# A change to a kernel

A Trainium2 kernel in raw Bass. Each change is traced through the code before it is run; then its result is given, and at the end why.

## The inputs

From the reference program:

~~~python
D_MODEL = 1024
BATCH = 1
SEQ = 1024
DEPTH = 2
CTX_LEN = 256
GRID_W = 64
EXPAND = 2
D_INNER = EXPAND * D_MODEL
D_A = D_INNER // 2
D_B = D_INNER - D_A
N_HEADS_A = 4
HEAD_DIM_A = D_A // N_HEADS_A
N_GROUPS_B = 4
GROUP_B = D_B // N_GROUPS_B
N_GROUPS_C = 4
GROUP_C = D_INNER // N_GROUPS_C
POOL_WINDOWS = (2, 4, 8, 16)
CONV_W = 3
CHUNK = 64
N_GATES = 4 * N_HEADS_A
W_IN_EVEN = 5 * D_A + 2 * D_B + N_GATES
W_IN_ODD = 2 * D_INNER
EPS = 1e-6
kernel_name = 'hybrid_mlstm_fourier_pool_dit'
f32 = jnp.float32
_drawn_inputs = setup_inputs
def setup_inputs(seed: int = 0) -> dict:
    key = jax.random.key(seed)
    ks = jax.random.split(key, 20)
    n_even = (DEPTH + 1) // 2
    n_odd = DEPTH // 2
    nrm = jax.random.normal
    x = nrm(ks[0], (BATCH, SEQ, D_MODEL), f32)
    c = nrm(ks[1], (BATCH, D_MODEL), f32)
    ctx = nrm(ks[2], (BATCH, CTX_LEN, D_MODEL), f32)
    c_ctx = nrm(ks[3], (D_MODEL,), f32)
    ada_w = nrm(ks[4], (DEPTH, D_MODEL, 3 * D_MODEL), f32) * (0.5 * D_MODEL ** -0.5)
    ada_b = 0.02 * nrm(ks[5], (DEPTH, 3 * D_MODEL), f32)
    norm_g = 1.0 + 0.1 * nrm(ks[6], (DEPTH, D_MODEL), f32)
    win_even = nrm(ks[7], (n_even, D_MODEL, W_IN_EVEN), f32) * (D_MODEL ** -0.5)
    i_bias = 0.1 * nrm(ks[8], (n_even, 2, N_HEADS_A), f32)
    f_bias = jnp.linspace(3.0, 6.0, N_HEADS_A, dtype=f32) + 0.1 * nrm(ks[9], (n_even, 2, N_HEADS_A), f32)
    gate_b_even = jnp.stack([i_bias[:, 0], f_bias[:, 0], i_bias[:, 1], f_bias[:, 1]], axis=1).reshape(n_even, N_GATES)
    conv_qk_even = nrm(ks[10], (n_even, CONV_W, 2 * D_A), f32) * (CONV_W ** -0.5)
    head_norm_even = 1.0 + 0.1 * nrm(ks[11], (n_even, D_A), f32)
    fourier_w_even = nrm(ks[12], (n_even, N_GROUPS_B, GROUP_B, GROUP_B), f32) * (GROUP_B ** -0.5)
    wout_even = nrm(ks[13], (n_even, D_INNER, D_MODEL), f32) * (D_INNER ** -0.5)
    win_odd = nrm(ks[14], (n_odd, D_MODEL, W_IN_ODD), f32) * (D_MODEL ** -0.5)
    pool_w_odd = nrm(ks[15], (n_odd, N_GROUPS_C, GROUP_C, GROUP_C), f32) * (GROUP_C ** -0.5)
    pool_scale_odd = 1.0 + 0.1 * nrm(ks[16], (n_odd, D_INNER), f32)
    wout_odd = nrm(ks[17], (n_odd, D_INNER, D_MODEL), f32) * (D_INNER ** -0.5)
    final_g = 1.0 + 0.1 * nrm(ks[18], (D_MODEL,), f32)
    return {'x': x, 'c': c, 'ctx': ctx, 'c_ctx': c_ctx, 'ada_w': ada_w, 'ada_b': ada_b, 'norm_g': norm_g,
            'win_even': win_even, 'gate_b_even': gate_b_even, 'conv_qk_even': conv_qk_even,
            'head_norm_even': head_norm_even, 'fourier_w_even': fourier_w_even, 'wout_even': wout_even,
            'win_odd': win_odd, 'pool_w_odd': pool_w_odd, 'pool_scale_odd': pool_scale_odd,
            'wout_odd': wout_odd, 'final_g': final_g}
def setup_inputs(seed=0):
    import zlib
    import numpy as np
    out = dict(_drawn_inputs(seed))
    spreads = {}
    factors = {'ctx': 4.536, 'c_ctx': 2.78, 'head_norm_even': 4.202, 'pool_scale_odd': 2.984}
    for name, (base, spread) in spreads.items():
        noise = np.random.default_rng([zlib.crc32(name.encode()), seed]).standard_normal(out[name].shape)
        drawn = base * np.exp(spread * noise) if base else spread * noise
        out[name] = __import__('jax').numpy.asarray(drawn.astype(out[name].dtype))
    for name, factor in factors.items():
        out[name] = (out[name] * factor).astype(out[name].dtype)
    return out
~~~

## The kernel

This version passes the check below. Parts that the changes do not touch are left out, as marked.

~~~python
from contextlib import ExitStack
import numpy as np
import concourse.bass as bass
from concourse import mybir
F32 = mybir.dt.float32
F32R = mybir.dt.float32r
ALU = mybir.AluOpType
ACT = mybir.ActivationFunctionType
P = 128
D = 1024
KB = D // P
T = 1024
TC = 256
HALF = 512
HEADS = 4
DH = 256
# ... lines 17 to 22 left out
NCC, NCX = TC // CHUNK, T // CHUNK
NCH = NCC + NCX
BIG = 1e30
RADIX = 4
TF = T // RADIX
# ... lines 28 to 30 left out
ADA_CREDIT = 2
CREDIT = 8
STEP_CREDIT = 96
class Steps:
    def __init__(self, sem, base, names, times=1):
        self.sem, self.base, self.names, self.times = sem, base, list(names), times
# ... lines 37 to 39 left out
    def at(self, name, i=0):
        return self.base + i * len(self.names) + self.index[name] + 1
    @property
    def end(self):
        return self.base + self.times * len(self.names)
    def done(self, ins, name):
        assert self.names[self.next % len(self.names)] == name, (name, self.names[self.next % len(self.names)])
        self.next += 1
        ins.then_inc(self.sem, 1)
# ... lines 49 to 52 left out
def program(nc, x, c, ctx_in, c_ctx, ada_w, ada_b, norm_g, win_even, gate_b, conv_qk, head_norm, fourier_w,
# ... lines 54 to 56 left out
    with stack:
        def sem(name):
            return stack.enter_context(nc.semaphore(name))
        cursor = [-(-nc.sbuf_base // 64) * 64]
        def at(name, shape, dt, offset):
            return nc.alloc_sbuf_tensor_at(name, shape, dt, offset=offset)
        def size(shape):
            return -(-int(np.prod(shape[1:])) * 4 // 32) * 32
        def fixed(name, shape, dt=F32):
            t = at(name, shape, dt, cursor[0])
            cursor[0] += size(shape)
            return t
        class Region:
            def __init__(self, start):
                self.at = start
            def __call__(self, name, shape, dt=F32):
                t = at(name, shape, dt, self.at)
                self.at += size(shape)
                assert self.at <= nc.sbuf_usable_end, (name, self.at)
                return t
        ident = fixed("ident", [P, P])
        ones = fixed("ones", [P, P])
        mask = fixed("mask", [P, 2, CHUNK])
# ... lines 80 to 92 stand in the diff
        resid = fixed("resid", [P, KB, T])
        arena = cursor[0]
        ADA_B, NORM_G, FINAL_G, HEAD_G, POOL_S, C_VEC, CONV = 0, 48, 64, 72, 80, 96, P
        r = Region(arena)
        hc_hi = r("hc_hi", [P, KB, TC], F32R)
# ... lines 98 to 128 stand in the diff
        k_t = r("k_t", [P, 2, TC + T])
        k_tok = r("k_tok", [P, NCH, DH])
        v_tok = r("v_tok", [P, NCH, DH + 1])
        cst = r("cst", [P, 2, 2, DH + 1])
        gg = r.at
# ... lines 134 to 141 left out
        dn = r("dn", [P, 2, 4])
# ... lines 143 to 187 left out
        ps = [stack.enter_context(nc.psum_tensor(f"ps{i}", [P, 2, HALF], F32)) for i in range(4)]
        g_dram = nc.dram_tensor("g_scratch", [8, TC + T], F32)
        s_dram = nc.dram_tensor("s_scratch", [8, 2 * NCH], F32)
        w_landed = [sem("w_landed0"), sem("w_landed1")]
        w_high = sem("w_high")
        w_ready = sem("w_ready")
        unit_done = sem("unit_done")
        unit_out = sem("unit_out")
# ... lines 196 to 207 stand in the diff
        c_gbc = sem("c_gbc")
        c_four = sem("c_four")
        c_fw = sem("c_fw")
        c_inv = sem("c_inv")
        c_out = [sem("c_out0"), sem("c_out1")]
        DIRS = (0, 1)
        pos = {"pe": STEP_CREDIT, "act": STEP_CREDIT, "dve": STEP_CREDIT}
        sems = {"pe": pe_step, "act": act_step, "dve": dve_step}
# ... lines 216 to 222 left out
        NT = T // P
        st_vec = stage({"pe": ["vecT"], "act": ["silu_c"], "dve": ["vec"]})
        st_tok = stage({"pe": ["t0", "t1"], "act": ["c0", "c1"]}, NT // 2)
        st_tokc = stage({"pe": ["t0", "t1"], "act": ["c0", "c1"]})
        st_gain = stage({"dve": ["gain"]})
        def norm_stage(parts, last=False):
# ... lines 229 to 240 left out
                        v.append(f"lo{n}{k - 1}")
                if not last:
                    v.append(f"lo{n}{KB - 1}")
            return stage({"pe": ["sum0"] + [f"s{n}{k}" for n in range(1, parts) for k in range(KB)],
                          "act": a, "dve": v})
# ... lines 246 to 252 stand in the diff
            head_act.append(f"silu_{n}")
        for n in ("k", "v"):
            head_pe += [f"{n}T0", f"{n}T1"]
            head_dve += [f"{n}tok0", f"{n}tok1"]
        SEQ = [(j, d) for j in range(NCH) for d in DIRS]
# ... lines 258 to 299 left out
        we = win_even[0].rearrange("(k p) m -> p k m", p=P)
# ... lines 301 to 310 left out
        def accumulate(act, u, ev, layer, SD, i, last=1):
            for m in range(KB):
                act.wait_ge(unit_done, u + m + 1 + CREDIT)
                act.wait_ge(dve_step, SD.at(f"acc{m - 2}" if m >= 2 else f"z{m}" if m < last else f"z{m}b", i))
                act.activation(ev[m % 2][:], ps[m % 2][:].rearrange("p a b -> p (a b)"), ACT.Identity,
                               scale=mod[:, layer, 16 + m, 0:1], bias=zero[:]).then_inc(unit_out, 1)
        def gather(dve, dst, i):
            for n, bank in enumerate((ps[2][:, 1, :], ps[3][:, 0, :], ps[3][:, 1, :])):
                cnt = min(4, NCH - 4 * n)
                ins = dve.tensor_copy(dst[:, 4 * n:4 * n + cnt, i * P:(i + 1) * P],
# ... lines 321 to 328 left out
        def _(sp):
            sp.dma_start(ident[:], tab_ident).then_inc(c_const, 16)
            sp.dma_start(mask[:], tab_mask).then_inc(c_const, 16)
            sp.wait_ge(rows_clear, 1)
            rows = lambda a: a.rearrange("(k p) -> k p", p=P)
            for t, a0, n, src in ((0, ADA_B, 48, ada_b.rearrange("l (k p) -> (l k) p", p=P)),
# ... lines 335 to 339 left out
                sp.dma_start(vrow[a0:a0 + n, t, :], src).then_inc(c_vec, 16)
            def ada(lay, i):
                for j in range(2):
                    sp.wait_ge(ada_used, 6 * lay + 2 * i + j - 1 + ADA_CREDIT)
                    sp.dma_start(ada_buf[j][:], ada_v[:, lay, :, bass.ds(2 * i + j, 1), :].rearrange(
                        "p k b m -> p k (b m)")).then_inc(c_ada[j], 16)
            def tokens(i):
# ... lines 347 to 369 stand in the diff
            with sp.Fori(0, HEADS) as h:
                b = h * len(HEAD_UNITS)
                for n, part in enumerate((0, 1, 2, 3, 4)):
                    for i in range(2):
                        load(b + 2 * n + i, i, we[:, :, bass.ds(h * DH + part * D + i * P, P)], KB)
                for i in range(2):
                    load(b + 10 + i, i, woe[:, bass.ds(2 * h, 2), i * 512:(i + 1) * 512], 2)
            with sp.Fori(0, GROUPS) as g:
                b = g * len(FOUR_UNITS) + B_FOUR
                for n, part in enumerate((5, 6)):
                    for i in range(2):
                        load(b + 2 * n + i, i, we[:, :, bass.ds(g * DH + part * D + i * P, P)], KB)
                    if n == 0:
                        sp.wait_ge(pe_step, st_four["pe"].at("cf", g - 1))
# ... lines 384 to 397 left out
            for i in range(NT // 2):
                for j in range(2):
                    sp.wait_ge(act_step, st_end["act"].at(f"c{j}", i))
                    sp.dma_start(out[0, (2 * i + j) * P:(2 * i + j + 1) * P, :], o_tok[j][:]).then_inc(c_out[j], 16)
            for j in range(2):
                sp.wait_ge(c_out[j], 16 * (NT // 2))
        @block.gpsimd
        def _(pool):
            pool.memset(ones[:], 1.0).then_inc(act_step, STEP_CREDIT)
# ... lines 407 to 413 stand in the diff
                ubase, bbase = base
                per, nb = sum(units), len(units)
                for j in range(nb):
                    before = sum(units[:j - 1]) if j >= 1 else -units[-1]
                    s = j % 2
                    pool.wait_ge(w_landed[s], 16 * (i * (nb // 2) + (bbase + j) // 2 + 1))
                    pool.wait_ge(unit_done, i * per + ubase + before + CREDIT)
                    pool.tensor_tensor(w_hi[s][:], w_raw[s][:], zero[:].to_broadcast([P, D]), ALU.add
                                       ).then_inc(w_high, 1)
# ... lines 423 to 428 stand in the diff
                split((U_FOUR, B_FOUR), i, FOUR_UNITS)
            with pool.Fori(0, GROUPS) as i:
                split((U_POOL, B_POOL), i, POOL_UNITS)
        @block.tensor
        def _(pe):
            def three(dst, ah, al, bh, bl, start, stop):
                pe.matmul(dst, ah, bh, start=start, stop=False)
                pe.matmul(dst, ah, bl, start=False, stop=False)
                return pe.matmul(dst, al, bh, start=False, stop=stop)
# ... lines 438 to 441 left out
            def token_tile(st, i, j, landed):
                pe.wait_ge(c_tok[j], landed)
                pe.wait_ge(act_step, st["act"].at(f"c{j}", i - 1) if st is st_tok
                           else st_tok["act"].at(f"c{j}", NT // 2 - 1))
                for k in range(KB):
# ... lines 447 to 470 stand in the diff
                    if n == 0:
                        pe.wait_ge(dve_step, st["dve"].at(f"add{KB - 1}"))
                        st["pe"].done(pe.matmul(bank, ones[:], total[:, 0:width], start=True, stop=True), "sum0")
                    else:
                        for k in range(KB):
                            pe.wait_ge(act_step, st["act"].at(f"sq{n}{k}"))
                            st["pe"].done(pe.matmul(bank, ones[:], sq[k % 2][:, 0:width],
# ... lines 478 to 500 stand in the diff
            def begin(b):
                pe.wait_ge(w_ready, b + 1 + CREDIT)
            def unit(s, u, lhs, rhs, ks, ready=None, after_half=None):
                pe.wait_ge(unit_out, u - 1 + CREDIT)
                bank = ps[s]
                for half in range(2):
                    if ready:
                        pe.wait_ge(dve_step, ready[half])
# ... lines 509 to 517 left out
            pe.wait_ge(dve_step, st_gate["dve"].end)
            with pe.Fori(0, HEADS) as h:
                b, u = h * len(HEAD_UNITS), h * HU
                SA, SD, SP_ = st_head["act"], st_head["dve"], st_head["pe"]
                def project(n, context=None, after_half=None):
                    begin(b + n)
                    if context is not None:
                        pe.wait_ge(ctx_out, h * 4 + context + 1)
# ... lines 526 to 535 left out
                def turn(src, name):
                    for ch in range(NCH):
                        col = ch * P
                        bank = (ps[2][:, 1, :], ps[3][:, 0, :], ps[3][:, 1, :])[col // HALF]
                        m = pe.transpose(bank[:, col % HALF:col % HALF + P], src[:, ch * P:(ch + 1) * P], ident[:])
                    SP_.done(m, name)
                def second_keys(_):
                    pe.wait_ge(act_step, SA.at("silu_k1", h))
                    pe.wait_ge(dve_step, SD.at("ktok0", h))
                    turn(k_t[:, 1, :], "kT1")
                pe.wait_ge(act_step, SA.at("silu_k0", h))
                turn(k_t[:, 0, :], "kT0")
                project(5, 3, after_half=second_keys)
                pe.wait_ge(ctx_out, h * 4 + 4)
# ... lines 550 to 552 left out
                pe.wait_ge(ctx_out, h * 4 + 5)
# ... lines 554 to 568 left out
                for s, (j, d) in enumerate(SEQ):
# ... lines 570 to 579 left out
                    if j < NCH - 1:
                        pe.wait_ge(act_step, SA.at(f"kw{j}{d}", h))
# ... lines 582 to 587 left out
                for i in range(2):
                    pe.wait_ge(dve_step, SD.at(f"h{NCH - 1}1", h))
# ... lines 590 to 596 left out
                for i in range(2):
                    pe.wait_ge(act_step, SA.at(f"sq{i}", h))
# ... lines 599 to 609 left out
            with pe.Fori(0, GROUPS) as g:
# ... lines 611 to 628 left out
                for n, (arr, tb) in enumerate(((0, 0), (0, 1), (2, 0), (2, 1), (3, 0), (1, 0), (3, 1), (1, 1))):
                    bank = ps[2 + (n % 4) // 2][:, n % 2, :]
# ... lines 631 to 636 left out
                for i in range(2):
                    pe.wait_ge(dve_step, SD.at("V7", g))
                    for rr in range(RADIX):
                        dst = ps[2 + i][:, rr // 2, (rr % 2) * TF:(rr % 2 + 1) * TF]
# ... lines 641 to 683 left out
        def _(act):
            def flat(bank):
                return bank[:].rearrange("p a b -> p (a b)")
# ... lines 687 to 699 left out
            def norm(st, parts, sq, t_, rs):
                last = parts[0][4] is None
                def square(n, k):
                    src, t0, width = parts[n][:3]
                    if n == 0 and k >= 2:
                        act.wait_ge(dve_step, st["dve"].at(f"add{max(k - 2, 1)}"))
                    elif n and k >= 2:
                        act.wait_ge(pe_step, st["pe"].at(f"s{n}{k - 2}"))
                    elif n > 1:
                        act.wait_ge(pe_step, st["pe"].at(f"s{n - 1}{KB - 2 + k}"))
                    elif n:
                        act.wait_ge(dve_step, st["dve"].at(f"add{KB - 1}"))
                    st["act"].done(act.activation(sq[k % 2][:, 0:width], src[:, k, t0:t0 + width], ACT.Square),
                                   f"sq{n}{k}")
                def root(n):
                    act.wait_ge(pe_step, st["pe"].at(f"s{n}{KB - 1}" if n else "sum0"))
                    if n:
                        act.wait_ge(dve_step, st["dve"].at(f"t{n - 1}{KB - 1}"))
                    width = parts[n][2]
                    st["act"].done(act.activation(rs[:, 0:width], ps[2 + n // 2][:, n % 2, 0:width], ACT.Sqrt,
                                                  scale=1.0 / D, bias=eps[:]), f"std{n}")
                for k in range(KB):
                    square(0, k)
                root(0)
                for n, (src, t0, width, shift, hi) in enumerate(parts):
                    for k in range(KB):
                        if not last:
                            act.wait_ge(dve_step, st["dve"].at(f"t{n}{k}"))
                            st["act"].done(act.activation(hi[:, k, t0:t0 + width], t_[(n * KB + k) % 3][:, 0:width],
                                                          ACT.Identity, bias=shift(k)), f"hi{n}{k}")
                        if n + 1 < len(parts):
                            square(n + 1, k)
                    if n + 1 < len(parts):
                        root(n + 1)
# ... lines 734 to 738 left out
            SG = st_gate
# ... lines 740 to 770 left out
            with act.Fori(0, HEADS) as h:
# ... lines 772 to 777 left out
                for n, name in enumerate(("q0", "q1", "k0", "k1", "v0", "v1")):
# ... lines 779 to 791 left out
                    if name[0] == "q":
                        ins = act.activation(q_t[:, i, :], cv[:, TC:TC + T], ACT.Silu)
                    else:
                        ins = act.activation(k_t[:, i, :], cv[:], ACT.Silu)
# ... lines 796 to 799 left out
                for s, (j, d) in enumerate(SEQ):
                    if j < NCH - 1:
                        if j > 0:
                            act.wait_ge(pe_step, SPE.at(f"U{j - 1}{d}", h))
# ... lines 804 to 815 left out
                for i in range(2):
                    act.wait_ge(unit_done, u + 7 + i + CREDIT)
                    if i == 0:
                        act.wait_ge(act_step, SA.at(f"I{NCH - 1}1", h))
                    act.activation(ev_a[i][:], flat(ps[i]), ACT.Sigmoid).then_inc(unit_out, 1)
# ... lines 821 to 824 left out
                act.activation(ev_a[0][:], flat(ps[0]), ACT.Silu).then_inc(unit_out, 1)
                act.wait_ge(pe_step, SPE.at("hsum", h))
# ... lines 827 to 829 left out
            act.wait_ge(dve_step, st_head["dve"].end)
# ... lines 831 to 834 left out
            with act.Fori(0, GROUPS) as g:
                u = g * FU + U_FOUR
                SA, SD, SPE = st_four["act"], st_four["dve"], st_four["pe"]
                for i in range(2):
                    act.wait_ge(unit_done, u + 1 + i + CREDIT)
                    act.copy(u_f[:, i, :], flat(ps[i])).then_inc(unit_out, 1)
                act.wait_ge(pe_step, SPE.at("cf", g))
# ... lines 842 to 844 left out
                act.activation(ev_f[0][:], flat(ps[0]), ACT.Silu).then_inc(unit_out, 1)
                for i in range(2):
                    act.wait_ge(pe_step, SPE.at(f"Y{i}", g))
# ... lines 848 to 851 left out
            act.wait_ge(dve_step, st_four["dve"].end)
            norm(st_n1, [(resid, n * HALF, HALF, lambda k: mod[:, 1, k, 0:1], h_hi) for n in range(2)],
                 m_sq, m_t, m_rs)
            act.wait_ge(dve_step, st_n1["dve"].end)
            with act.Fori(0, GROUPS) as g:
# ... lines 857 to 861 left out
                act.drain()
                for m in range(4):
                    act.wait_ge(unit_done, u + 1 + m + CREDIT)
                    act.copy(u_p[:, m, :], flat(ps[m % 2])).then_inc(unit_out, 1)
# ... lines 866 to 868 left out
                def gate(m):
                    act.wait_ge(unit_done, u + 5 + m + CREDIT)
                    act.activation(ev_p[m][:], flat(ps[m % 2]), ACT.Silu).then_inc(unit_out, 1)
# ... lines 872 to 880 left out
                for m in range(3):
# ... lines 882 to 884 left out
                    act.activation(u_p[:, m, :], flat(ps[m % 2]), ACT.Identity, scale=p_scale[:, m:m + 1],
                                   bias=zero[:]).then_inc(unit_out, 1)
# ... lines 887 to 889 left out
                act.wait_ge(pe_step, st_pool["pe"].at("half", g))
# ... lines 891 to 895 left out
                act.activation(u_p[:, 3, b], ps[1][:, 1, :], ACT.Identity, scale=p_scale[:, 3:4],
                               bias=zero[:]).then_inc(unit_out, 1)
# ... lines 898 to 901 left out
            act.wait_ge(dve_step, st_pool["dve"].end)
            norm(st_n2, [(resid, n * HALF, HALF, None, None) for n in range(2)], m_sq, m_t, m_rs)
            for i in range(NT // 2):
                for j in range(2):
                    act.wait_ge(pe_step, st_end["pe"].at(f"t{j}", i))
                    if i:
                        act.wait_ge(c_out[j], 16 * i)
                    st_end["act"].done(act.copy(o_tok[j][:], flat(ps[2 + j])), f"c{j}")
        @block.vector
# ... lines 911 to 923 stand in the diff
                                                vec[:, NORM_G + 8 * lay:NORM_G + 8 * lay + 8], ALU.add, ALU.mult)
            modulate(0, 6 + ADA_CREDIT)
# ... lines 926 to 938 stand in the diff
                    dve.drain()
                    def low(k):
                        dve.wait_ge(act_step, st["act"].at(f"hi{n}{k}"))
                        st["dve"].done(dve.scalar_tensor_tensor(lo[:, k, t0:t0 + width],
                                                                t_[(n * KB + k) % 3][:, 0:width],
                                                                shift(k), hi[:, k, t0:t0 + width].bitcast(F32),
                                                                ALU.add, ALU.subtract), f"lo{n}{k}")
                    for k in range(KB):
                        cell = src[:, k, t0:t0 + width]
                        turn = n * KB + k
                        if hi is not None and turn >= 3:
                            dve.wait_ge(dve_step, st["dve"].at(f"lo{(turn - 3) // KB}{(turn - 3) % KB}"))
                        st["dve"].done(dve.scalar_tensor_tensor(cell if hi is None else t_[turn % 3][:, 0:width], cell,
                                                                gain_col(k), rs[:, 0:width], ALU.mult, ALU.mult),
                                       f"t{n}{k}")
                        if k >= 1 and hi is not None:
# ... lines 955 to 967 stand in the diff
                dve.wait_ge(act_step, SA.at("yh0", i))
                SD.done(dve.tensor_tensor(yl[:, 0, :], y[:, 0, :], yh[:, 0, :].bitcast(F32), ALU.subtract), "yl0")
                for x, half in (("a", slice(0, HALF)), ("b", slice(HALF, T))):
                    if x == "a":
                        dve.wait_ge(act_step, SA.at("silu_a", i))
                    else:
                        dve.wait_ge(unit_out, silu + 1 + CREDIT)
                    SD.done(gated(1, half), f"z1{x}")
                    dve.wait_ge(act_step, SA.at(f"yh1{x}", i))
# ... lines 977 to 1002 stand in the diff
            dve.memset(g_d[:], 0.0)
            dve.memset(g_small[:], 0.0)
            dve.drain()
            dve.memset(g_s[:, ::CHUNK], 0.0)
            dve.wait_ge(act_step, SG["act"].at("ln"))
            dve.scalar_tensor_tensor(g_f[:], g_f[:], 0.0, g_e[:], ALU.min, ALU.subtract)
            dve.drain()
            dve.tensor_tensor_scan(g_b[:], g_s[:], g_f[:], 0.0, ALU.mult, ALU.add)
            dve.drain()
            dve.tensor_tensor(g_i[:], g_i[:], g_b[:], ALU.subtract)
# ... lines 1013 to 1018 stand in the diff
                dve.tensor_copy(dst[32:64, 0:TC], src[32:64, 0:TC][:, ::-1])
                return dve.tensor_copy(dst[32:64, TC:TC + T], src[32:64, TC:TC + T][:, ::-1])
            ch = lambda a: a[:].rearrange("p (c t) -> p c t", t=CHUNK)
            SG["dve"].done(natural(g_nat, g_i), "g_nat")
            dve.tensor_tensor(g_small[:, 0, 1:NCH], g_g[:, CHUNK - 1:TC + T - CHUNK:CHUNK],
                              g_b[:, CHUNK - 1:TC + T - CHUNK:CHUNK], ALU.add)
            dve.tensor_copy(g_small[:, 2, :], g_g[:, CHUNK - 1::CHUNK])
            dve.drain()
# ... lines 1027 to 1031 left out
            dve.tensor_tensor(g_f[:], g_b[:], g_g[:], ALU.add)
            dve.drain()
            dve.wait_ge(act_step, SG["act"].at("w"))
            SG["dve"].done(natural(g_s, g_i), "w_nat")
            SG["dve"].done(natural(g_b, g_g), "e_in")
            dve.wait_ge(act_step, SG["act"].at("em"))
# ... lines 1038 to 1044 stand in the diff
                        cols[:, n, lo_:hi_, :].rearrange("p c (d r) -> p c d r", d=2),
# ... lines 1046 to 1052 stand in the diff
                u = h * HU
                SA, SD, SPE = st_head["act"], st_head["dve"], st_head["pe"]
                sc = float(DH) ** -0.5
                for d in DIRS:
                    dve.tensor_copy(h_cols[:, :, :, d:d + 1], cols[:, :, :, bass.ds(h + 4 * d, 1)])
                    dve.tensor_copy(h_sc[:, d:d + 1], chunk_sc[:, bass.ds(h + 4 * d, 1)])
                dve.memset(cb[:, 0:T + 2:T + 1], 0.0)
                dve.memset(cbc[:, 0:TC + 2:TC + 1], 0.0)
                for n, name in enumerate(("q0", "q1", "k0", "k1")):
                    if n == 0:
                        dve.drain()
                    wcol = lambda tap: vec[:, bass.ds(2 * h + (CONV + 16 * tap + 8 * (n // 2) + n % 2), 1)]
                    dve.wait_ge(unit_out, u + n + 1 + CREDIT)
                    if n:
                        dve.wait_ge(act_step, SA.at(f"silu_{('q0', 'q1', 'k0')[n - 1]}", h))
                    parts = [(cb, T, slice(TC, TC + T))]
# ... lines 1069 to 1072 left out
                    dve.drain()
                    for src, w, dst in parts:
                        dve.scalar_tensor_tensor(cv[:, dst], src[:, 1:w + 1], wcol(1), cv[:, dst], ALU.mult, ALU.add)
                    dve.drain()
                    for src, w, dst in parts:
                        ins = dve.scalar_tensor_tensor(cv[:, dst], src[:, 2:w + 2], wcol(2), cv[:, dst], ALU.mult,
# ... lines 1079 to 1082 left out
                for name, dst in (("k", k_tok), ("v", v_tok)):
                    for i in range(2):
                        dve.wait_ge(pe_step, SPE.at(f"{name}T{i}", h))
# ... lines 1086 to 1094 left out
                def front(j, d):
                    n = nat_chunk(d, j)
                    t = (n - NCC) * CHUNK
                    if j >= NCC:
                        dve.wait_ge(pe_step, SPE.at(f"S{j}{d}", h))
                        dve.wait_ge(act_step, SA.at(f"D{j}{d}", h))
                        SD.done(dve.scalar_tensor_tensor(pr[d][:], ps[0][:, d, 0:CHUNK], sc, ee[d][:], ALU.mult,
                                                         ALU.mult), f"P{j}{d}")
                        dve.wait_ge(act_step, SA.at(f"I{j}{d}", h))
# ... lines 1104 to 1106 left out
                def back(j, d):
                    n = nat_chunk(d, j)
                    if j >= NCC:
                        nb = ps[1][:, d, :]
                        dve.wait_ge(pe_step, SPE.at(f"N{j}{d}", h))
                        den = nb[:, DH:DH + 1]
                        dve.tensor_scalar(dn[:, d, 0:1], den, -1.0, col(2, n, d), ALU.mult, ALU.max)
                        dve.drain()
                        dve.tensor_tensor(dn[:, d, 1:2], dn[:, d, 0:1], den, ALU.max)
                        dve.drain()
                        dve.reciprocal(dn[:, d, 2:3], dn[:, d, 1:2])
                        dve.drain()
                        hs = h_tok[:, n - NCC, :]
                        if j - NCC < NCX // 2:
                            ins = dve.tensor_scalar(hs, nb[:, 0:DH], dn[:, d, 2:3], None, ALU.mult)
                        else:
                            ins = dve.scalar_tensor_tensor(hs, nb[:, 0:DH], dn[:, d, 2:3], hs, ALU.mult, ALU.add)
                        SD.done(ins, f"h{j}{d}")
                    if j < NCH - 1:
                        dve.wait_ge(pe_step, SPE.at(f"U{j}{d}", h))
                        dec = h_sc[:, d, 1, j:j + 1]
                        for i in range(2):
                            ins = dve.scalar_tensor_tensor(cst[:, d, i, :], cst[:, d, i, :], dec,
                                                           ps[2 + d][:, i, 0:DH + 1], ALU.mult, ALU.add)
                        SD.done(ins, f"C{j}{d}")
                for s, (j, d) in enumerate(SEQ):
# ... lines 1133 to 1135 left out
                    if s:
                        back(*SEQ[s - 1])
                        dve.drain()
                back(*SEQ[-1])
                for i in range(2):
                    dve.wait_ge(pe_step, SPE.at(f"hT{i}", h))
# ... lines 1142 to 1146 left out
                dve.wait_ge(act_step, SA.at("hstd", h))
                dve.reciprocal(cv[:, 0:T], cv[:, 0:T])
                dve.drain()
                for i in range(2):
                    ins = dve.tensor_tensor(q_t[:, i, :], q_t[:, i, :], cv[:, 0:T], ALU.mult)
# ... lines 1152 to 1159 left out
            with dve.Fori(0, GROUPS) as g:
# ... lines 1161 to 1172 left out
                for n, (arr, tb) in enumerate(((0, 0), (0, 1), (2, 0), (2, 1), (3, 0), (1, 0), (3, 1), (1, 1))):
                    bank = ps[2 + (n % 4) // 2][:, n % 2, :]
# ... lines 1175 to 1177 left out
                    if arr in (0, 2):
                        ins = dve.tensor_copy(pq[:, tb, arr, :], bank)
                    elif arr == 3:
                        ins = dve.tensor_copy(f_b[:], bank)
                    else:
# ... lines 1183 to 1185 left out
                        ins = dve.tensor_tensor(pq[:, tb, 3, hi_], bank[:, hi_], f_b[:, lo_], ALU.subtract)
# ... lines 1187 to 1195 left out
            for g, win in enumerate(WINDOWS):
                u = g * PU + U_POOL
                SA, SD = st_pool["act"], st_pool["dve"]
                half = win // 2
# ... lines 1200 to 1271 left out
def tables():
# ... lines 1273 to 1275 left out
    norm = 1.0 / np.sqrt(T * DH)
# ... lines 1277 to 1293 left out
def kernel(**inputs):
# ... lines 1295 to 1304 left out
    args.append(nc.dram_tensor("out_0_dram", _OUT[0], _mybir.dt.from_np(_np.dtype(_OUT[1])),
                               kind="ExternalOutput").ap())
# ... lines 1307 to 1309 left out
~~~

## The check

Each version is built for the chip and then run in the instruction-level simulator with its race detector on. The run must end, and the outputs must be finite and agree with the reference within bounds. A version can fail by a data race, a semaphore race, a deadlock, NaN or inf, wrong values, a read of memory that it has not written, or a refusal by the build. The simulator fills memory that was never written with NaN and refuses most reads of bytes that still belong to an earlier tile. The race detector takes semaphore waits and drains, with what follows from them, as order. Queue order serves between TensorE's matmuls and transposes, except in the row-tile case below; on another engine it does not order a compute instruction's write after an earlier compute instruction's read, whatever the distance. It also counts as data races, when nothing orders them, two engines on one PSUM bank and 32-partition quadrant, reads included; two matmuls from different row tiles of one tiling mode into one bank and quadrant; and two Pool instructions in which different Q7 cores both read or both write the same 16 partitions, the cores being counted from each operand's start partition. A wait on an engine's compute instruction covers its earlier compute instructions. Most reads of SBUF or PSUM bytes last written under another tensor's name are refused, padding included.

## Change 1, to the kernel above

~~~diff
--- before.py
+++ after.py
@@ -80,13 +80,14 @@
         zero = fixed("zero", [P, 1])
         eps = fixed("eps", [P, 1])
         p_scale = fixed("p_scale", [P, 4])
-        seed = fixed("seed", [P, 5])
+        seed = fixed("seed", [P, 7])
         vec = fixed("vec", [P, 176])
         mod = fixed("mod", [P, 2, 24, 2])
         gain = fixed("gain", [P, 3, KB])
         chunk_sc = fixed("chunk_sc", [P, 8, 2, NCH])
         w_raw = [fixed(f"w_raw{i}", [P, D]) for i in range(2)]
         w_hi = [fixed(f"w_hi{i}", [P, D], F32R) for i in range(2)]
+        mrow = [at(f"mrow{i}", [2, HALF], F32, cursor[0] + i * size([P, D])) for i in range(2)]
         w_lo = [fixed(f"w_lo{i}", [P, D], F32R) for i in range(2)]
         h_hi = fixed("h_hi", [P, KB, T], F32R)
         h_lo = fixed("h_lo", [P, KB, T], F32R)
@@ -98,31 +99,35 @@
         hc_lo = r("hc_lo", [P, KB, TC], F32R)
         cols = r("cols", [P, 3, NCH, 8])
         after_ctx = r.at
+        g_in = r("g_in", [P, KB, 16])
+        g_bias = r("g_bias", [P, 1])
+        c_silu = r("c_silu", [P, KB, 2])
+        before_tok = r.at
         tok = [r(f"tok{i}", [P, D]) for i in range(2)]
+        vrow = r("vrow", [P, 2, P])
+        r.at = max(r.at, before_tok + 3 * size([P, KB, P]))
+        after_tok = r.at
         xc_t = r("xc_t", [P, KB, TC])
         n_sq = [r(f"n_sq{i}", [P, HALF]) for i in range(2)]
         n_t = [r(f"n_t{i}", [P, HALF]) for i in range(3)]
         n_rs = r("n_rs", [P, HALF])
         ada_buf = [r(f"ada_buf{i}", [P, KB, HALF]) for i in range(2)]
-        vrow = r("vrow", [P, 2, P])
-        c_silu = r("c_silu", [P, KB, 2])
-        r = Region(after_ctx)
-        g_w = r("g_w", [P, KB, 2, P])
-        g_wh = r("g_wh", [P, KB, 2, P], F32R)
-        g_wl = r("g_wl", [P, KB, 2, P], F32R)
-        g_in = r("g_in", [P, KB, 16])
+        ada_end = r.at
+        r = Region(before_tok)
+        g_w = r("g_w", [P, KB, P])
+        g_wh = r("g_wh", [P, KB, P], F32R)
+        g_wl = r("g_wl", [P, KB, P], F32R)
+        r = Region(after_tok)
         g_i = r("g_i", [64, TC + T])
         g_f = r("g_f", [64, TC + T])
         g_e = r("g_e", [64, TC + T])
         g_b = r("g_b", [64, TC + T])
-        g_small = r("g_small", [64, 3, NCH])
-        g_bias = r("g_bias", [64, 2])
-        r = Region(after_ctx)
         g_g = r("g_g", [64, TC + T])
         g_d = r("g_d", [64, TC + T])
-        g_nat = r("g_nat", [64, TC + T])
         g_s = r("g_s", [64, TC + T])
-        assert r.at <= after_ctx + 3 * size([P, KB, 2, P])
+        g_nat = at("g_nat", [64, TC + T], F32, r.at - 2 * size([64, TC + T]))
+        g_small = r("g_small", [64, 3, NCH])
+        assert r.at <= ada_end - size([P, KB, HALF])
         r = Region(after_ctx)
         q_t = r("q_t", [P, 2, T])
         kk = r.at
@@ -196,12 +201,13 @@
         ctx_out = sem("ctx_out")
         pe_step, act_step, dve_step = sem("pe_step"), sem("act_step"), sem("dve_step")
         rows_clear = sem("rows_clear")
-        bias_clear = sem("bias_clear")
         c_const = sem("c_const")
         c_vec = sem("c_vec")
         c_tok = [sem("c_tok0"), sem("c_tok1")]
         c_ada = [sem("c_ada0"), sem("c_ada1")]
         ada_used = sem("ada_used")
+        ada_row = sem("ada_row")
+        ada_col = sem("ada_col")
         c_gate = sem("c_gate")
         c_rows = sem("c_rows")
         c_bc = sem("c_bc")
@@ -246,7 +252,7 @@
         st_n0 = norm_stage(3)
         st_gate = stage({"pe": ["gates", "colsA", "colsW", "colsE"],
                          "act": ["ln", "w", "em"],
-                         "dve": ["w_lo", "f", "G", "g_nat", "a_nat", "w_in", "w_nat", "e_in", "e_nat", "cols"]})
+                         "dve": ["f", "G", "g_nat", "a_nat", "w_in", "w_nat", "e_in", "e_nat", "cols"]})
         head_act, head_dve, head_pe = [], [], []
         for n in ("q0", "q1", "k0", "k1"):
             head_dve.append(f"conv_{n}")
@@ -347,23 +353,21 @@
                 for j in range(2):
                     sp.wait_ge(pe_step, st_tok["pe"].at(f"t{j}", i - 1))
                     sp.dma_start(tok[j][:], x[0, bass.ds((2 * i + j) * P, P), :]).then_inc(c_tok[j], 16)
+            tokens(0)
             with sp.Fori(0, 3) as i:
-                tokens(i)
                 ada(0, i)
-            tokens(3)
+                tokens(i + 1)
+            sp.dma_start(g_in[:], we[:, :, 7 * D:7 * D + 16]).then_inc(c_gate, 16)
+            for kind in range(2):
+                for d in range(2):
+                    row = 2 * d + kind
+                    sp.dma_start(g_bias[64 * kind + 32 * d:64 * kind + 32 * d + 4, 0:1],
+                                 gate_b[0, 4 * row:4 * row + 4].rearrange("(r o) -> r o", o=1)).then_inc(c_gate, 16)
             for j in range(2):
                 sp.wait_ge(pe_step, st_tok["pe"].at(f"t{j}", NT // 2 - 1))
                 sp.dma_start(tok[j][:], ctx_in[0, j * P:(j + 1) * P, :]).then_inc(c_tok[j], 16)
             with sp.Fori(0, 3) as i:
                 ada(1, i)
-            sp.wait_ge(dve_step, st_n0["dve"].end)
-            sp.dma_start(g_in[:], we[:, :, 7 * D:7 * D + 16]).then_inc(c_gate, 16)
-            sp.wait_ge(bias_clear, 1)
-            for kind in range(2):
-                for d in range(2):
-                    row = 2 * d + kind
-                    sp.dma_start(g_bias[32 * d:32 * d + 4, kind:kind + 1],
-                                 gate_b[0, 4 * row:4 * row + 4].rearrange("(r o) -> r o", o=1)).then_inc(c_gate, 16)
             def load(b, j, src, k):
                 sp.wait_ge(w_ready, b - 1 + CREDIT)
                 sp.dma_start(w_raw[j % 2][:].rearrange("p (k m) -> p k m", k=k), src).then_inc(w_landed[j % 2], 16)
@@ -407,7 +411,8 @@
             pool.memset(eps[:], EPS).then_inc(dve_step, STEP_CREDIT)
             pool.memset(zero[:], 0.0).then_inc(unit_done, CREDIT)
             for n, (counter, start) in enumerate(((w_ready, CREDIT), (unit_out, CREDIT), (pe_step, STEP_CREDIT),
-                                                  (ctx_out, 1), (ada_used, ADA_CREDIT))):
+                                                  (ctx_out, 1), (ada_used, ADA_CREDIT), (ada_row, ADA_CREDIT),
+                                                  (ada_col, ADA_CREDIT))):
                 pool.memset(seed[:, n:n + 1], 0.0).then_inc(counter, start)
             pool.drain()
             def split(base, i, units):
@@ -423,6 +428,7 @@
                     pool.wait_ge(w_high, i * nb + bbase + j + 1)
                     pool.tensor_tensor(w_lo[s][:], w_raw[s][:], w_hi[s][:].bitcast(F32), ALU.subtract
                                        ).then_inc(w_ready, 1)
+            pool.wait_ge(ada_col, 12 + ADA_CREDIT)
             with pool.Fori(0, HEADS) as i:
                 split((0, 0), i, HEAD_UNITS)
             with pool.Fori(0, GROUPS) as i:
@@ -447,24 +453,42 @@
                     m = pe.transpose(ps[2 + j][:, k // 4, (k % 4) * P:(k % 4 + 1) * P],
                                      tok[j][:, k * P:(k + 1) * P], ident[:])
                 st["pe"].done(m, f"t{j}")
-            def modulation(lay, i):
+            def sums(i, j, bank=None, free=True):
+                pe.wait_ge(c_ada[j], 16 * i + 16)
+                if free:
+                    pe.wait_ge(ada_row, 2 * i + j - 1 + ADA_CREDIT)
+                for k in range(KB):
+                    m = pe.matmul((ps[0][:, j] if bank is None else bank)[0:2, :], c_silu[:, k, :], ada_buf[j][:, k, :], start=(k == 0),
+                                  stop=(k == KB - 1))
+                m.then_inc(ada_used, 1)
+            def columns(lay, i, j):
+                pe.wait_ge(ada_row, 2 * i + j + 1 + ADA_CREDIT)
+                for n in range(4):
+                    m = pe.matmul(ps[1][:, lay, bass.ds((2 * i + j - 6 * lay) * 8 + 2 * n, 2)],
+                                  mrow[j][:, n * P:(n + 1) * P], ident[0:2, 0:2], start=True, stop=True)
+                m.then_inc(ada_col, 1)
+            pe.wait_ge(act_step, st_vec["act"].at("silu_c"))
+            for j in range(2):
+                token_tile(st_tok, 0, j, 16)
+            with pe.Fori(0, 3) as i:
+                sums(i, 0)
+                sums(i, 1)
+                columns(0, i, 0)
                 for j in range(2):
-                    pe.wait_ge(c_ada[j], 16 * (3 * lay + i + 1))
-                    for m4 in range(4):
-                        for k in range(KB):
-                            m = pe.matmul(ps[0][:, lay, bass.ds((2 * i + j) * 8 + 2 * m4, 2)],
-                                          ada_buf[j][:, k, m4 * P:(m4 + 1) * P], c_silu[:, k, :],
-                                          start=(k == 0), stop=(k == KB - 1))
-                    m.then_inc(ada_used, 1)
-            pe.wait_ge(act_step, st_vec["act"].at("silu_c"))
-            with pe.Fori(0, 3) as i:
-                for j in range(2):
-                    token_tile(st_tok, i, j, 16 * i + 16)
-                modulation(0, i)
-            for j in range(2):
-                token_tile(st_tok, 3, j, 16 * 3 + 16)
+                    token_tile(st_tok, i + 1, j, 16 * i + 32)
+                columns(0, i, 1)
             for j in range(2):
                 token_tile(st_tokc, 0, j, 16 * (NT // 2) + 16)
+            def between(n):
+                if n == 1:
+                    sums(3, 0)
+                    sums(3, 1)
+                elif n == 2:
+                    columns(1, 3, 0)
+                    columns(1, 3, 1)
+                    sums(4, 0)
+                    sums(4, 1)
+                    sums(5, 0, bank=ps[3][:, 1], free=False)
             def norm(st, widths, sq, total, between=None):
                 for n, width in enumerate(widths):
                     bank = ps[2 + n // 2][:, n % 2, 0:width]
@@ -478,23 +502,27 @@
                                                     start=(k == 0), stop=(k == KB - 1)), f"s{n}{k}")
                     if between:
                         between(n)
-            norm(st_n0, (HALF, HALF, TC), n_sq, n_t[0], lambda n: modulation(1, n))
-            pe.wait_ge(dve_step, st_gate["dve"].at("w_lo"))
-            for kind, bank in ((0, ps[0]), (1, ps[1])):
-                for half in range(2):
-                    for k in range(KB):
-                        s = slice(half * HALF, (half + 1) * HALF)
-                        three(bank[:, half, :], g_wh[:, k, kind, :], g_wl[:, k, kind, :], h_hi[:, k, s], h_lo[:, k, s],
-                              k == 0, k == KB - 1)
+            norm(st_n0, (HALF, HALF, TC), n_sq, n_t[0], between)
+            pe.wait_ge(dve_step, st_n0["dve"].end)
+            for half in range(2):
                 for k in range(KB):
-                    m = three(ps[3][:, kind, 0:TC], g_wh[:, k, kind, :], g_wl[:, k, kind, :], hc_hi[:, k, :],
-                              hc_lo[:, k, :], k == 0, k == KB - 1)
+                    s = slice(half * HALF, (half + 1) * HALF)
+                    three(ps[2][:, half, :], g_wh[:, k, :], g_wl[:, k, :], h_hi[:, k, s], h_lo[:, k, s],
+                          k == 0, k == KB - 1)
+            for k in range(KB):
+                m = three(ps[3][:, 0, 0:TC], g_wh[:, k, :], g_wl[:, k, :], hc_hi[:, k, :], hc_lo[:, k, :],
+                          k == 0, k == KB - 1)
             st_gate["pe"].done(m, "gates")
+            columns(1, 4, 0)
+            columns(1, 4, 1)
+            sums(5, 1)
+            columns(1, 5, 0)
+            columns(1, 5, 1)
             for n, (name, src, want) in enumerate((("colsA", g_nat, "a_nat"), ("colsW", g_s, "w_nat"),
                                                    ("colsE", g_e, "e_nat"))):
                 pe.wait_ge(dve_step, st_gate["dve"].at(want))
                 for ch in range(NCH):
-                    bank = (ps[0], ps[1], ps[3])[n]
+                    bank = (ps[0], ps[2], ps[3])[n]
                     m = pe.transpose(bank[:, ch // 8, (ch % 8) * 64:(ch % 8) * 64 + 64],
                                      src[:, ch * CHUNK:(ch + 1) * CHUNK], ident[0:64, 0:64])
                 st_gate["pe"].done(m, name)
@@ -911,13 +939,21 @@
         def _(dve):
             def flat(bank):
                 return bank[:].rearrange("p a b -> p (a b)")
+            dve.memset(g_bias[:], 0.0)
             dve.memset(vrow[:], 0.0).then_inc(rows_clear, 1)
             dve.wait_ge(pe_step, st_vec["pe"].at("vecT"))
             st_vec["dve"].done(dve.tensor_copy(vec[:], ps[0][:, 0, 0:176]), "vec")
+            def rows(i, j, bank=None):
+                dve.wait_ge(ada_used, 2 * i + j + 1 + ADA_CREDIT)
+                dve.wait_ge(ada_col, 2 * i + j - 1 + ADA_CREDIT)
+                dve.tensor_copy(mrow[j][:], (ps[0][:, j] if bank is None else bank)[0:2, :]).then_inc(ada_row, 1)
+            with dve.Fori(0, 3) as i:
+                rows(i, 0)
+                rows(i, 1)
             def modulate(lay, blocks):
-                dve.wait_ge(ada_used, blocks)
+                dve.wait_ge(ada_col, blocks)
                 for s in range(2):
-                    dve.tensor_tensor(mod[:, lay, :, s], ps[0][:, lay, 0:48].rearrange("p (b s) -> p b s", s=2)[:, :, s],
+                    dve.tensor_tensor(mod[:, lay, :, s], ps[1][:, lay, 0:48].rearrange("p (b s) -> p b s", s=2)[:, :, s],
                                       vec[:, ADA_B + 24 * lay:ADA_B + 24 * lay + 24], ALU.add)
             def gains(n, lay, s):
                 return dve.scalar_tensor_tensor(gain[:, n, :], mod[:, lay, 8:16, s], 1.0,
@@ -926,13 +962,29 @@
             dve.drain()
             gains(0, 0, 0)
             st_gain["dve"].done(gains(1, 0, 1), "gain")
-            def norm(st, parts, sq, t_, rs):
+            def gate_weights():
+                dve.wait_ge(pe_step, st_tokc["pe"].end)
+                dve.memset(g_w[:], 0.0)
+                dve.wait_ge(c_gate, 16 * 5)
+                dve.drain()
+                for kind in range(2):
+                    for d in range(2):
+                        row = 2 * d + kind
+                        dve.tensor_copy(g_w[:, :, 64 * kind + 32 * d:64 * kind + 32 * d + 4],
+                                        g_in[:, :, 4 * row:4 * row + 4])
+                dve.drain()
+                dve.tensor_copy(g_wh[:], g_w[:])
+                dve.drain()
+                dve.tensor_tensor(g_wl[:], g_w[:], g_wh[:].bitcast(F32), ALU.subtract)
+            def norm(st, parts, sq, t_, rs, meanwhile=None, between=None):
                 width = parts[0][2]
                 for k in range(1, KB):
                     dve.wait_ge(act_step, st["act"].at(f"sq0{k}"))
                     st["dve"].done(dve.tensor_tensor(t_[0][:, 0:width], (sq[0] if k == 1 else t_[0])[:, 0:width],
                                                      sq[k % 2][:, 0:width], ALU.add), f"add{k}")
                     dve.drain()
+                if meanwhile:
+                    meanwhile()
                 for n, (src, t0, width, gain_col, shift, hi, lo) in enumerate(parts):
                     dve.wait_ge(act_step, st["act"].at(f"std{n}"))
                     st["dve"].done(dve.reciprocal(rs[:, 0:width], rs[:, 0:width]), f"rs{n}")
@@ -955,13 +1007,12 @@
                             low(k - 1)
                     if hi is not None:
                         low(KB - 1)
+                    if between:
+                        between(n)
             norm(st_n0, [(resid, 0, HALF, lambda k: gain[:, 0, k:k + 1], lambda k: mod[:, 0, k, 0:1], h_hi, h_lo),
                          (resid, HALF, HALF, lambda k: gain[:, 0, k:k + 1], lambda k: mod[:, 0, k, 0:1], h_hi, h_lo),
                          (xc_t, 0, TC, lambda k: gain[:, 1, k:k + 1], lambda k: mod[:, 0, k, 1:2], hc_hi, hc_lo)],
-                 n_sq, n_t, n_rs)
-            modulate(1, 12 + ADA_CREDIT)
-            dve.drain()
-            gains(2, 1, 0)
+                 n_sq, n_t, n_rs, gate_weights, lambda n: [rows(n + 2, j) for j in range(2)] if n else None)
             def gated_parts(SA, SD, i, gated, y, yh, yl, silu):
                 dve.wait_ge(unit_out, silu + CREDIT)
                 SD.done(gated(0, slice(0, T)), "z0")
@@ -977,26 +1028,13 @@
                     SD.done(dve.tensor_tensor(yl[:, 1, half], y[:, 1, half], yh[:, 1, half].bitcast(F32),
                                               ALU.subtract), f"yl1{x}")
             SG = st_gate
-            dve.wait_ge(dve_step, st_n0["dve"].end)
-            dve.memset(g_bias[:], 0.0).then_inc(bias_clear, 1)
-            dve.memset(g_w[:], 0.0)
-            dve.wait_ge(c_gate, 16 * 5)
-            dve.drain()
-            for kind in range(2):
-                for d in range(2):
-                    row = 2 * d + kind
-                    dve.tensor_copy(g_w[:, :, kind, 32 * d:32 * d + 4], g_in[:, :, 4 * row:4 * row + 4])
-            dve.drain()
-            dve.tensor_copy(g_wh[:], g_w[:])
-            dve.drain()
-            SG["dve"].done(dve.tensor_tensor(g_wl[:], g_w[:], g_wh[:].bitcast(F32), ALU.subtract), "w_lo")
             dve.wait_ge(pe_step, SG["pe"].at("gates"))
-            for kind, dst, bank in ((0, g_i, ps[0]), (1, g_f, ps[1])):
-                bc = slice(kind, kind + 1)
-                dve.tensor_scalar(dst[0:32, 0:TC], ps[3][0:32, kind, 0:TC], g_bias[0:32, bc], None, ALU.add)
-                dve.tensor_scalar(dst[0:32, TC:TC + T], flat(bank)[0:32], g_bias[0:32, bc], None, ALU.add)
-                dve.tensor_scalar(dst[32:64, 0:TC], ps[3][32:64, kind, 0:TC][:, ::-1], g_bias[32:64, bc], None, ALU.add)
-                ins = dve.tensor_scalar(dst[32:64, TC:TC + T], flat(bank)[32:64][:, ::-1], g_bias[32:64, bc], None,
+            for kind, dst in ((0, g_i), (1, g_f)):
+                r0, r1, r2 = 64 * kind, 64 * kind + 32, 64 * kind + 64
+                dve.tensor_scalar(dst[0:32, 0:TC], ps[3][r0:r1, 0, 0:TC], g_bias[r0:r1], None, ALU.add)
+                dve.tensor_scalar(dst[0:32, TC:TC + T], flat(ps[2])[r0:r1], g_bias[r0:r1], None, ALU.add)
+                dve.tensor_scalar(dst[32:64, 0:TC], ps[3][r1:r2, 0, 0:TC][:, ::-1], g_bias[r1:r2], None, ALU.add)
+                ins = dve.tensor_scalar(dst[32:64, TC:TC + T], flat(ps[2])[r1:r2][:, ::-1], g_bias[r1:r2], None,
                                         ALU.add)
             SG["dve"].done(ins, "f")
             dve.memset(g_s[:], 1.0)
@@ -1013,6 +1051,8 @@
             dve.tensor_copy(g_d[:, CHUNK::CHUNK], g_b[:, CHUNK - 1:TC + T - CHUNK:CHUNK])
             dve.drain()
             SG["dve"].done(dve.tensor_tensor_scan(g_g[:], g_d[:], g_i[:], 0.0, ALU.add, ALU.max), "G")
+            rows(5, 0, bank=ps[3][:, 1])
+            rows(5, 1)
             dve.wait_ge(dve_step, SG["dve"].at("G"))
             def natural(dst, src):
                 dve.tensor_copy(dst[0:32, :], src[0:32, :])
@@ -1038,7 +1078,7 @@
             SG["dve"].done(natural(g_e, g_f), "e_nat")
             dve.wait_ge(c_bc, 16)
             dve.drain()
-            for n, (name, bank) in enumerate((("colsA", ps[0]), ("colsW", ps[1]), ("colsE", ps[3]))):
+            for n, (name, bank) in enumerate((("colsA", ps[0]), ("colsW", ps[2]), ("colsE", ps[3]))):
                 dve.wait_ge(pe_step, SG["pe"].at(name))
                 for lo_, hi_ in ((0, 8), (8, NCH)):
                     dve.tensor_copy(
@@ -1046,7 +1086,9 @@
                         bank[:, lo_ // 8, 0:(hi_ - lo_) * 64].rearrange("p (c d r) -> p c d r", d=2, r=32)[:, :, :, 0:4])
             dve.drain()
             dve.tensor_scalar(cols[:, 1], cols[:, 1], float(DH) ** -0.5, None, ALU.mult)
-            SG["dve"].done(dve.tensor_copy(dn[:, 0, 0:1], zero[:]), "cols")
+            modulate(1, 12 + ADA_CREDIT)
+            dve.drain()
+            SG["dve"].done(gains(2, 1, 0), "cols")
             dve.drain()
             dve.wait_ge(c_const, 32)
             with dve.Fori(0, HEADS) as h:
~~~

### Trace

1. Hunks in order.
 - Allocations: `seed` has 7 columns. `mrow0/1` [2,512] lie on the bytes of `w_lo0/1`.
 - Arena: `g_in`, `g_bias` [P,1] and `c_silu` get their own bytes. `g_w/g_wh/g_wl` [P,8,128] lie over `tok` and `vrow`. The `g_*` rows lie over `xc_t` to `ada_buf0`, with `g_nat` on `g_d`.
 - Semaphores: `bias_clear` goes; `ada_row` and `ada_col` come. `"w_lo"` leaves `st_gate`.
 - SP: `tokens(0)` moves ahead and the gate DMAs come early.
 - Pool: two more credits and a wait `ada_col, 12 + ADA_CREDIT`.
 - PE: `sums` (2 x 512 rows in ps[0], once in ps[3][:,1]), `columns` (into ps[1]), `between`; one gate projection in ps[2] and ps[3][:,0]; `colsW` goes to ps[2].
 - DVE: `rows`, `gate_weights`, the gate reads at partitions 64 to 127, and `modulate(1)` at the end.

2. Space. `CHUNK` is not printed, but `turn` steps `ch * P` over NCH chunks and `ch // 8` must stay below 2, so it is 128 and NCH is 10. Fixed tensors: 4000 bytes of small ones, 24576 for six `w_*`, 65536 for `h_hi/h_lo`, 32768 for `resid`: 126880. `hc_*` 16384 and `cols` 960 give 144224 at `after_ctx`. Then 512+32+64, 3 x 4096 = 12288, and 20480 + 32768 for `xc_t` to `ada_buf1`: `ada_end` is 210368 plus the base. The Trainium skill's SBUF page gives about 208 KiB usable, 212992, so for this region alone 2624 bytes are left for `nc.sbuf_base`, which is not printed. `seed` stays at 32 bytes. It fits with a small base; this stays a residual risk. The inner assert: 7 x 5120 + 128 = 35968, against 53248 - 16384 = 36864. It holds.

3. Do the waits of the modulation ring close, with credit 2?
 - `sums(0,0)` and `(0,1)` need `ada_row` 1 and 2, which are the credits. `rows(0,0)` needs `ada_used` 3 and `ada_col` 1. `columns(0,0,0)` needs `ada_row` 3.
 - At i=1, `rows(1,0)` needs `ada_col` 3, given by `columns(0,0,0)`. `sums(1,0)` needs `ada_row` 3, so the old row has left ps[0][:,0].
 - At i=2, `columns(0,2,1)` brings `ada_col` to 8, which is `modulate(0, 6 + ADA_CREDIT)`.
 - SP refills `ada_buf[j]` at `6*lay+2i+j-1+2`, after the sums two back. `c_ada[j]` has one DMA in flight at a time. Token counts: 16, then 16*i+32 up to 64, then 80.

4. Could the second layer deadlock? PE runs `sums(3,*)` after part 1's sums; DVE runs `rows(3,*)` after its part 1, needing `ada_used` 9 and 10 and `ada_col` 7 and 8. PE then finishes part 2's sums (fed by ACT's squares, which need DVE's `t1`, before `rows(3)`), and `columns(1,3,*)` need 9 and 10. `sums(4,*)` follow. `sums(5,0)` needs `c_ada[0]` 96, whose DMA needs `ada_used` 11: `sums(4,0)` is the ninth. `rows(4,*)` need `ada_used` 11, 12 and `ada_col` 9, 10, all given. After the gates, `columns(1,4,*)` need 11, 12; `sums(5,1)` needs `ada_row` 12. `rows(5,*)` come after `"G"`, needing `ada_used` 13, 14 and `ada_col` 11, 12. No cycle arises.

5. Can a credit be confused with a real increment? DVE first raises `ada_row` after `ada_col` 1, a credit given after the `ada_row` credit on Pool. PE first raises `ada_used` after `ada_row` 1, whose credit follows that of `ada_used`. `ada_col` is first raised after `ada_row` 3, hence after DVE saw its credit. Each threshold has one cause.

6. PSUM banks. `sums(0,0)` overwrites the bank of `vecT`; PE waits `silu_c`, as the replaced `modulation` did on the same bank. The ACT line is left out. `modulate(0)` reads ps[1][:,0] while later `columns` write ps[1][:,1], another bank. `sums(5,0)` takes ps[3][:,1] without a free wait; its earlier reader is ACT's context copy, and PE has since waited ACT's `sq2` squares, which follow it. Gates in ps[2] and ps[3][:,0] come after `st_n0["dve"].end`, itself after ACT's `std2`. DVE's gate reads touch ps[2] and ps[3][:,0] while PE writes ps[0][:,1] and ps[1][:,1]. `colsA` waits `a_nat`, after `rows(5,1)`. ps[1] stays whole until `modulate(1)`, and PE's heads wait `st_gate["dve"].end`, whose last step is now `gains(2,1,0)`.

7. Flags and values. Every `sums` group runs k=0..7 without another group in its bank; by the Trainium skill's PSUM page `start` clears bits, not data, so the single-matmul `columns` leave neighbours intact. `mrow.T @ ident[0:2,0:2]` gives [128,2] at column (2i+j-6lay)*8+2n, the old 24 x 2 order. K=2 and K=128 matmuls both start at row 0.

8. Is `g_bias` cleared before its DMAs, with `bias_clear` gone? DVE clears it just before `vrow`, and SP waits `rows_clear`, which covers the earlier memset. `wait_ge(c_gate, 16 * 5)` takes all five DMAs in total and precedes both the `g_in` copies and the bias reads.

9. Reuse of bytes.
 - `g_w*`: DVE waits `st_tokc["pe"].end`, so `tok` is read out; `vrow` was read by `vecT`, which DVE waited for. PE's wait for `st_n0` end covers the earlier `g_wl` write, replacing `"w_lo"`.
 - `g_i` to `g_b` over `xc_t`, `n_sq`, `n_t`, `n_rs`: DVE waits `"gates"`, which followed `st_n0` end, ordering DVE's own reads too.
 - `g_g`, `g_d`, `g_s`, `g_small` lie on `ada_buf0`, last read by `sums(5,0)`, issued before the gates. `sums(5,1)` reads `ada_buf1`, outside them.
 - `g_nat` on `g_d`: the scan reading `g_d` is finished at `dve.wait_ge(dve_step, SG["dve"].at("G"))`, and `natural` writes all 64 rows. A later `g_d` read in the left-out lines cannot be checked.
 - `mrow` on `w_lo`: Pool waits `ada_col` 14, all twelve `columns`. `w_lo` is then fully rewritten under its own name.

10. New operands. `tensor_scalar(dst[0:32], ps[3][64:96], g_bias[64:96])` moves quadrant 2 to 0. Input and scalar share their start; there is one PSUM tensor and no second SBUF tensor. The skill's VectorE page tracks input and output start quadrants separately, so such an instruction exists. Rows 64*kind+32*d match both the weight columns and the bias.

11. Removed `dn` copy: `back` writes each `dn` column before its read. Its marker is taken by `gains`, and a drain stands between `modulate(1)` and it.

12. No fault is found. The riskiest new access is DVE's `g_s` and `g_d` writes over `ada_buf0`, closed by the wait on `"gates"` after `sums(5,0)`. What remains is the tight space and the unseen lines around `g_d`. The forecast is that the version should pass.

Verdict before the run: it passes the check (chance of passing: 83 in 100).

### Result

The version passed the check.

## Why change 1 passed

A near version failed with a data race:

~~~text
PsumBankConflict: PSUM bank conflict (core 0): PE WRITE(ps3) and the earlier Activation READ(ps3) both use PSUM bank 6, partitions 0-31, and nothing orders them: the earlier instruction is Activation instruction #54 and engine PE is only synchronized with Activation instructions through #53.
Prior Instruction I-4098 : ACT Activation wait:S[dve_step]>=137 out=[dt.float32@n_rs_86_set:[[512, 128], [1, 256]]] in=[dt.float32@ps3_set:[[1024, 128], [1, 256]], dt.float32@eps_53_set:[[1, 128], [1, 1]], 0.0009765625, 0] func=ActivationFunctionType.Sqrt  update:S[act_step]++1
[cut]
~~~

From that version to this one:

~~~diff
--- before.py
+++ after.py
@@ -454,10 +454,10 @@
                                      tok[j][:, k * P:(k + 1) * P], ident[:])
                 st["pe"].done(m, f"t{j}")
-            def sums(i, j, bank=ps[0], free=True):
+            def sums(i, j, bank=None, free=True):
                 pe.wait_ge(c_ada[j], 16 * i + 16)
                 if free:
                     pe.wait_ge(ada_row, 2 * i + j - 1 + ADA_CREDIT)
                 for k in range(KB):
-                    m = pe.matmul(bank[0:2, j, :], c_silu[:, k, :], ada_buf[j][:, k, :], start=(k == 0),
+                    m = pe.matmul((ps[0][:, j] if bank is None else bank)[0:2, :], c_silu[:, k, :], ada_buf[j][:, k, :], start=(k == 0),
                                   stop=(k == KB - 1))
                 m.then_inc(ada_used, 1)
@@ -489,5 +489,5 @@
                     sums(4, 0)
                     sums(4, 1)
-                    sums(5, 0, bank=ps[3], free=False)
+                    sums(5, 0, bank=ps[3][:, 1], free=False)
             def norm(st, widths, sq, total, between=None):
                 for n, width in enumerate(widths):
@@ -944,8 +944,8 @@
             dve.wait_ge(pe_step, st_vec["pe"].at("vecT"))
             st_vec["dve"].done(dve.tensor_copy(vec[:], ps[0][:, 0, 0:176]), "vec")
-            def rows(i, j, bank=ps[0]):
+            def rows(i, j, bank=None):
                 dve.wait_ge(ada_used, 2 * i + j + 1 + ADA_CREDIT)
                 dve.wait_ge(ada_col, 2 * i + j - 1 + ADA_CREDIT)
-                dve.tensor_copy(mrow[j][:], bank[0:2, j, :]).then_inc(ada_row, 1)
+                dve.tensor_copy(mrow[j][:], (ps[0][:, j] if bank is None else bank)[0:2, :]).then_inc(ada_row, 1)
             with dve.Fori(0, 3) as i:
                 rows(i, 0)
@@ -1052,5 +1052,5 @@
             dve.drain()
             SG["dve"].done(dve.tensor_tensor_scan(g_g[:], g_d[:], g_i[:], 0.0, ALU.add, ALU.max), "G")
-            rows(5, 0, bank=ps[3])
+            rows(5, 0, bank=ps[3][:, 1])
             rows(5, 1)
             dve.wait_ge(dve_step, SG["dve"].at("G"))
~~~

The easiest place to break is `sums(5, 0, bank=ps[3][:, 1], free=False)`. It runs in `between(2)`, after the third part's sums, two `columns` calls and `sums(4, 0)` and `sums(4, 1)`, with no `ada_row` wait of its own.

Those sums lie in `ps[2 + n // 2][:, n % 2, 0:width]`, which for n=2 is `ps[3][:, 0, 0:256]`. ACT's `root(2)` reads that bank with a Sqrt. On ACT, PE has waited only as far as the squares; the Sqrt follows the last of them, `square(2, 7)`, on ACT's queue.

The near version passed `bank=ps[3]` and indexed `bank[0:2, j, :]`, so j=0 wrote `ps[3][0:2, 0, :]`, bank 6. The message names the pair: a PE write against a 256-wide Sqrt into `n_rs`, Activation #54, with PE synchronized only through #53.

The differing lines move write and read to `ps[3][:, 1]`, the other bank. Its earlier reader, likely ACT's context copy (lines left out), precedes squares that PE has awaited.

The deciding rule is the checker's and the Trainium skill's PSUM page's: two engines may not use one bank and quadrant unordered. That page reports `PSUM_COLLISION` on trn2 for such pairs. The near version on a chip: not run.

The trace in hindsight. Step 6 decided the case: it placed `sums(5,0)` in `ps[3][:,1]` and ordered that bank's earlier reader through the `sq2` squares. It did not set that write against ACT's Sqrt `std2` in `ps[3][:,0]`, the neighbour the near version hit, and the last step ranked `g_s` and `g_d` over `ada_buf0` as riskier. Recounted and right: 210368, 35968 against 36864, `ada_used` 11 for the last even DMA, `ada_col` 14.

The pass settles, for the build and simulator, step 2's doubt about `nc.sbuf_base` within 2624 bytes and step 9's about later `g_d` reads. Step 2's `CHUNK`, step 6's `vecT` and context-copy readers, and step 9's `vrow` rested partly on left-out lines.

To carry over. When matmuls are slipped between the parts of a norm without a free wait, work out the exact PSUM bank of each index and check whether another engine's read of the preceding sum in that bank has been awaited, rather than only that engine's earlier instructions.
